# A change to a kernel

A Trainium2 kernel in raw Bass. Each change is traced through the code before it is run; then its result is given, and at the end why.

## The inputs

From the reference program:

~~~python
D_MODEL = 1024
BATCH = 1
SEQ = 256
DEPTH = 1
CTX_LEN = 256
GRID_W = 64
N_HEADS = 8
HEAD_DIM = 64
D_ATTN = N_HEADS * 2 * HEAD_DIM
D_HYENA = D_MODEL
SHORT_CONV = 3
FILTER_EMB = 33
FILTER_ORDER = 64
DECAY_TARGET = 1e-2
FAST_DECAY_PCT = 0.3
SLOW_DECAY_PCT = 1.5
D_FF = 2816
ROPE_THETA = 10000.0
Q_BLOCK = 128
N_MOD = 9
N_PROJ = 3 * D_HYENA + 3 * D_ATTN + 2 * D_MODEL
SPLITS = (3 * D_HYENA, 3 * D_HYENA + D_ATTN, 3 * D_HYENA + 2 * D_ATTN, 3 * D_HYENA + 3 * D_ATTN)
EPS = 1e-6
RWKV_HEAD = 64
RWKV_HEADS = 8
RWKV_DIM = RWKV_HEADS * RWKV_HEAD
W_LORA = 64
A_LORA = 64
G_LORA = 128
DECAY_SCALE = math.exp(-0.5)
LNX_EPS = 64e-5
ATT_HEADS = 8
ATT_KV_HEADS = 2
ATT_HEAD = 64
ATT_DIM = ATT_HEADS * ATT_HEAD
KV_DIM = ATT_KV_HEADS * ATT_HEAD
WINDOW = 128
BLOCK = 128
NEG_INF = -1e30
N_EXPERTS = 16
CAPACITY_FACTOR = 2
EXPERT_FF = 1024
NORM_EPS = 1e-6
RWKV_COLS = 3 * RWKV_DIM + G_LORA + 2 * W_LORA + 2 * A_LORA
_drawn_inputs = setup_inputs
def setup_inputs(seed=0):
    out = dict(first_inputs(seed))
    for name, value in second_inputs(seed + 1).items():
        if name != "x":
            out[name + "_2"] = value
    return out
def setup_inputs(seed=0):
    import zlib
    import numpy as np
    out = dict(_drawn_inputs(seed))
    spreads = {}
    factors = {'norm_g': 3.218,
     'hy_conv_b': 47.46,
     'filt_b1': 5.152,
     'filt_b2': 4.894,
     'filt_b3': 3.166,
     'filt_freq': 8.0,
     'lambda_q1': 5.025,
     'lambda_k1': 7.134,
     'subln_g': 92.349,
     'w_up_f_2': 3.54,
     'w_up_b_2': 3.886,
     'k_k_2': 200.0,
     'ln_x_b_2': 7.825,
     'attn_sink_2': 14.864,
     'a_up_f_2': 2.703,
     'a_up_b_2': 2.935,
     'k_a_2': 3.783,
     'ln_x_w_2': 2.955}
    for name, (base, spread) in spreads.items():
        noise = np.random.default_rng([zlib.crc32(name.encode()), seed]).standard_normal(out[name].shape)
        drawn = base * np.exp(spread * noise) if base else spread * noise
        out[name] = jnp.asarray(drawn.astype(out[name].dtype))
    for name, factor in factors.items():
        out[name] = (out[name] * factor).astype(out[name].dtype)
    return out
~~~

## The kernel

This version passes the check below. Parts that the changes do not touch are left out, as marked.

~~~python
import math
import numpy as np
import concourse.bass as bass
from concourse import mybir
from contextlib import ExitStack
P = 128
D = 1024
T = 256
KD = D // P
D_FF = 2816
FT = D_FF // P
N_MOD = 9
HEADS = 8
N_EXP = 16
CAP = 2 * T // N_EXP
FFT = 2 * T
SLAB = 16 * P
RING = 4
EX_RING = 16
GROUP = 4
N_GROUPS = N_EXP // GROUP
LAM_INIT = 0.8 - 0.6 * math.exp(-0.3 * 0)
DECAY_SCALE = math.exp(-0.5)
EPS = 1e-6
LNX_EPS = 64e-5
RW_TILES = [13, 14, 4, 5, 6, 7, 0, 1, 2, 3, 8, 9, 10, 11, 12]
US_K, US_R, US_V, US_G = 2, 6, 10, 14
COLS = [("b_ada", 72), ("g", 48), ("cw0", 24), ("cw1", 24), ("cw2", 24), ("cb", 24), ("hyb", 8), ("subg", 1),
# ... lines 29 to 33 left out
    COL0[_n] = _at
    _at += _c
N_COLS = _at
DENSE = [("ada_head", 8), ("ffn1_in", FT + 28), ("ffn1_out", 11), ("z", 12), ("qk", 8), ("v", 4), ("gates", 8),
         ("hyout", 4), ("daout", 4), ("wo", 4), ("ffn2_in", FT), ("ffn2_out", 11), ("rwkv", 18.5 + 8)]
N_DENSE = int(math.ceil(sum(n for _, n in DENSE)))
def _rot(n, banks=(0, 1, 2, 3)):
    return {b: len(range(i, n, len(banks))) for i, b in enumerate(banks)}
STAGES = [("mlp", {5: 3}), ("lam", {7: 1}), ("w4", _rot(8)), ("knorm", {5: 1}), ("kdft", _rot(10)),
          ("ada_head", {7: 2, 6: 2}), ("ffn1_in", {0: 11, 1: 11, 2: 11, 3: 11, 7: 7, 6: 7}), ("ffn1_out", _rot(8)),
          ("z", _rot(24)), ("qk", {**_rot(16), 5: 8, 6: 8}), ("ut", {5: 2, 6: 2}), ("v", _rot(16)),
          ("uspec", {0: 2, 1: 2, 2: 2, 3: 2}), ("yinv", _rot(8)), ("gates", _rot(16)),
          ("att", {0: 8, 1: 8, 2: 8, 3: 8, 5: 8, 6: 8, 7: 8}), ("onorm", {5: 1, 0: 1, 1: 1, 2: 1, 3: 1}),
          ("hyout", _rot(8)), ("daout", _rot(8)), ("wo", _rot(8)),
# ... lines 48 to 56 left out
FILLS = {}
# ... lines 58 to 62 left out
def constants():
# ... lines 64 to 71 left out
    decay = np.exp(-t * np.abs(deltas)).astype(f32)
# ... lines 73 to 83 left out
    fwd = np.concatenate([re, im, alt], axis=1)
    bwd = np.concatenate([re, -im, alt], axis=1)
    bwd[0] = 0.0
    fk = np.concatenate([fwd, bwd], axis=0)
    out["FK"] = fk.reshape(4, P, 5 * P).transpose(1, 0, 2).reshape(P, 20 * P).astype(f32)
    inv = np.concatenate([2 * re.T, 2 * im.T], axis=0) / FFT
    inv[0] = 1.0 / FFT
    inv[T] = last / FFT
# ... lines 92 to 114 left out
    for half in range(2):
        for par in range(2):
# ... lines 117 to 134 left out
N_SMALL = 4 * P + 1 + 64 + CAP + 4
N_MASKS = 2 * 4 * P + 14 * P + 2 * T
def blocks(w):
    k, n = w.shape
    return w.reshape(k // P, P, n // P, P).transpose(2, 0, 1, 3)
def slabs(b):
    b = b.reshape(-1, P, P)
    pad = -len(b) % 16
    if pad:
        b = np.concatenate([b, np.zeros((pad, P, P), b.dtype)])
    return b.reshape(-1, 16, P, P).transpose(0, 2, 1, 3).reshape(-1, P, SLAB)
def wide(w, n=256):
    return w.reshape(KD, P, -1, n).transpose(2, 1, 0, 3).reshape(-1, P, KD * n)
def k_pairs(w):
    return w.reshape(KD // 2, 2, P, D).transpose(0, 2, 1, 3).reshape(KD // 2, P, SLAB)
def cols(v):
    return v.reshape(-1, P).T
def pad_rows(v):
    return np.concatenate([v, np.zeros((P - v.shape[0], v.shape[1]), v.dtype)], axis=0)
def lay_out(inp):
    g = {k: np.asarray(v) for k, v in inp.items()}
    ada = np.stack([k_pairs(g["w_ada"][0][:, m * D:m * D + D]) for m in range(N_MOD)])
    def ffn_in(w):
        b = blocks(w)
        return np.stack([b[:FT], b[FT:]], axis=1)
    f1 = ffn_in(g["w_ff_in"][0, 0])
    mixed = []
    for i in range(5):
        mixed += [ada[2 + i], slabs(f1[4 * i:4 * i + 4])]
    mixed += [ada[7], ada[8], slabs(f1[20:22])]
    w_in = g["w_in"][0]
    w2 = g["w_in_2"][0]
    b2 = blocks(w2)
    order = [h for j in range(4) for h in (j, 4 + j)]
    qcols = np.concatenate([np.arange(1920 + 64 * h, 1920 + 64 * h + 64) for h in order])
# ... lines 170 to 173 left out
        blocks(g["w_proj_rwkv_2"][0]).reshape(-1, P, P), blocks(g["w_proj_attn_2"][0][arows]).reshape(-1, P, P),
        blocks(g["w_out_2"][0]).reshape(-1, P, P)])
    dense = np.concatenate([
        ada[0], ada[1], *mixed, slabs(blocks(g["w_ff_out"][0, 0])), slabs(blocks(w_in[:, :5 * D])),
        wide(w_in[:, 5 * D:6 * D]), slabs(blocks(w_in[:, 6 * D:])), slabs(blocks(g["w_hy_out"][0])),
        slabs(blocks(g["w_da_out"][0])), slabs(blocks(g["w_o"][0])), slabs(ffn_in(g["w_ff_in"][0, 1])),
        slabs(blocks(g["w_ff_out"][0, 1])), slabs(second)])
    assert dense.shape == (N_DENSE, P, SLAB), dense.shape
    gate, up, down = (np.stack([k_pairs(w) for w in g[n][0]]).reshape(N_GROUPS, GROUP, KD // 2, P, SLAB).swapaxes(1, 2)
                      for n in ("exp_w_gate_2", "exp_w_up_2", "exp_w_down_2"))
    gate_up = np.stack([gate, up], axis=2).reshape(N_GROUPS, -1, P, SLAB)
    experts = np.concatenate([gate_up, down.reshape(N_GROUPS, -1, P, SLAB)], axis=1).reshape(-1, P, SLAB)
    xT = g["x"][0].T.reshape(KD, P, T)
    cT = g["ctx"][0].T.reshape(KD, P, T)
    tokens = np.concatenate([xT, cT], axis=2).transpose(1, 0, 2).reshape(P, KD * 2 * T)
    cond = np.stack([cols(g["c"][0]), cols(g["c_ctx"])], axis=2).reshape(P, KD * 2)
    def mu(v):
        return v.reshape(15, P)[RW_TILES].T
# ... lines 192 to 207 left out
    filt = np.concatenate([w1, g["filt_w2"][0], g["filt_w3"][0]], axis=1)
    lora = np.concatenate([
        np.concatenate([g["w_up_f_2"][0], g["w_up_b_2"][0]], axis=0),
        np.concatenate([g["a_up_f_2"][0], g["a_up_b_2"][0]], axis=0), g["g_up_2"][0]], axis=1)
    router = g["w_router_2"][0].reshape(KD, P, N_EXP).transpose(1, 0, 2).reshape(P, KD * N_EXP)
    out = {"dense": dense, "experts": experts, "tokens": tokens, "cond": cond, "cols": cc, "filt": filt,
           "w4": g["filt_w4"][0], "lora": lora, "router": router}
    out.update(constants())
    return {k: np.ascontiguousarray(v) for k, v in out.items()}
_ARRAYS = ["dense", "experts", "tokens", "cond", "cols", "filt", "w4", "lora", "router", "zT", "decay", "Fu", "FK",
           "Finv", "rope", "small", "headbc", "masks"]
def build(nc, dram, out_dram):
    fp32 = mybir.dt.float32
    ALU = mybir.AluOpType
    ACT = mybir.ActivationFunctionType
    AXX = mybir.AxisListType.X
    mult, add, sub, mx_op, mn_op = ALU.mult, ALU.add, ALU.subtract, ALU.max, ALU.min
    ds = bass.ds
    ctx = ExitStack()
    with ctx:
        def sb(name, shape):
            return ctx.enter_context(nc.sbuf_tensor(name, shape, fp32))
        def sem(name):
            return ctx.enter_context(nc.semaphore(name))
        PAGE = 2048
        N_PAGES = 23
        arena = sb("arena", [P, N_PAGES * PAGE])
        def page(at, words, a=None):
            lo = int(at * PAGE)
            v = arena[:, lo:lo + words]
            return v if a is None else v.rearrange("p (n a) -> p n a", a=a)
        ring = [page(i, SLAB, P) for i in range(RING)]
        ring_wide = [page(i, SLAB, 256) for i in range(RING)]
        ring_flat = [page(i, SLAB) for i in range(RING)]
        EX_PAGES = [*range(11, 23), *range(RING)]
# ... lines 243 to 245 left out
        router = sb("router", [P, KD * N_EXP])
        mods = sb("mods", [P, N_MOD * KD * 2])
        cond = sb("cond", [P, KD * 2])
# ... lines 249 to 251 left out
        sd = sb("sd", [P, 512])
# ... lines 253 to 255 left out
        filt = page(20, 3 * 64)[0:64]
        zT = page(20.25, T)[0:33]
        fh = sb("fh", [64, 4 * T])
        tiny = sb("tiny", [P, 64])
        def c(name, j=0, n=1):
            return col_sb[:, COL0[name] + j:COL0[name] + j + n]
# ... lines 262 to 273 left out
        cond_v = cond_s[:, :].rearrange("p (k r) -> p k r", r=32)
# ... lines 275 to 278 left out
        def mod(m, r):
            return mods_v[:, m, :, r]
        def g(i):
            return c("g", 8 * i, 8)
        X = page(4, 4096, 512)
        h1 = page(6, 4096, 512)
        hid1 = page(8, FT * 512, 512)
        y1 = page(14, 4096, 512)
        hfil = page(8, 4096, 1024)
        habs = page(10, 4096, 1024)
        FK = page(12, 20 * P, 5 * P)
        decay = page(13.5, 2048, 1024)
        w4 = page(14.5, 2048)
        Kspec = page(16, 5 * 1024, 1024)
        Fu = page(18.5, 1024, 512)
        Finv = page(19, 1024, 256)
        rope = page(19.5, 512, 256)
# ... lines 296 to 301 left out
        Y = page(12, 4096, 1024)
# ... lines 303 to 305 left out
        gates = page(12, 4096, 256)
# ... lines 307 to 317 left out
        lora = page(17, 1024)
# ... lines 319 to 322 left out
        US = page(8, 15 * 256, 256)
# ... lines 324 to 341 left out
        QQ = page(15, 4096, 128)
        KT = page(17, 2048, 128)
        BT = page(18, 2048, 128)
        AM = page(19, 8192, 512)
        XT = page(4, 2048, 128)
# ... lines 347 to 349 left out
        NL = page(10.5, 1024, 128)
# ... lines 351 to 369 left out
        OH = page(10, 1024, 512)
        OHW = page(8, 1024, 512)
        OHT = page(10.5, 1024, 256)
# ... lines 373 to 383 left out
        ps = [ctx.enter_context(nc.psum_tensor(f"bank{i}", [P, 512], fp32)) for i in range(8)]
        slab_loaded = [sem(f"slab_loaded{i}") for i in range(RING)]
        slab_started = sem("slab_started")
        ex_loaded = [sem(f"ex_loaded{i}") for i in range(EX_RING)]
        ex_started = sem("ex_started")
        full = [sem(f"full{i}") for i in range(8)]
        evac = [sem(f"evac{i}") for i in range(8)]
        consts_in = sem("consts_in")
        filters_in = sem("filters_in")
        tokens_in = sem("tokens_in")
        spectra_in = sem("spectra_in")
        masks_in = sem("masks_in")
        eps_set = sem("eps_set")
        cond_zero = sem("cond_zero")
# ... lines 398 to 404 left out
        router_in = sem("router_in")
# ... lines 406 to 442 left out
        SCATTER = (2, 3, 5, 6)
        def take(pe, stage, b, k):
            v = FILLS[stage][b] + k
            if not (isinstance(v, int) and v == 0):
                pe.wait_ge(evac[b], v)
        def got(eng, stage, b, k):
            eng.wait_ge(full[b], FILLS[stage][b] + k + 1)
        def evacuated(eng, stage, b, k):
            eng.wait_ge(evac[b], FILLS[stage][b] + k + 1)
        class Steps:
            def __init__(self, eng, s):
                self.eng, self.s, self.n = eng, s, 0
            def do(self, ins):
                self.n += 1
                ins.then_inc(self.s, 1)
            def settle(self):
                self.eng.wait_ge(self.s, self.n)
        class Stream:
            def __init__(self, eng, loaded, started, slots, n):
                self.eng, self.loaded, self.started, self.slots, self.n = eng, loaded, started, slots, n
                self.slab, self.at, self.turn = 0, 0, 0
            def block(self):
                first = self.at == 0
                if first:
                    s = self.slab % self.n
                    self.eng.wait_ge(self.loaded[s], 16 * (self.slab // self.n + 1) + self.turn)
                blk_ap = self.slots[self.slab % self.n][:, self.at, :]
                self.at = (self.at + 1) % 16
                if self.at == 0:
                    self.slab += 1
                return blk_ap, first
            def whole(self, slots):
                assert self.at == 0
                s = self.slab % self.n
                self.eng.wait_ge(self.loaded[s], 16 * (self.slab // self.n + 1) + self.turn)
                self.slab += 1
                return slots[s]
            def loop(self, i, per):
                assert self.at == 0 and per % self.n == 0
                self.turn = i * (16 * per // self.n)
            def end_loop(self, per, turns):
                self.turn = 0
                self.slab += per * (turns - 1)
        @block.sync
        def _(sp):
# ... lines 488 to 502 left out
            for j in range(EX_RING):
                if j == EX_RING - RING:
                    sp.wait_ge(h_ready, 5)
                sp.dma_start(ex_flat[j], dram["experts"][j]).then_inc(ex_loaded[j], 16)
            with sp.Fori(1, 12 * N_EXP // EX_RING) as i:
                for j in range(EX_RING):
# ... lines 509 to 539 left out
        def _(pe):
            mm = nc.tensor.matmul
            st = Stream(pe, slab_loaded, slab_started, ring, RING)
            def product(out, k_tiles, rhs, last_sem=None):
                for k in range(k_tiles):
                    w, first = st.block()
                    ins = mm(out, lhsT=w, rhs=rhs(k), start=k == 0, stop=k == k_tiles - 1)
                    if first:
                        ins.then_inc(slab_started, 1)
                if last_sem is not None:
                    ins.then_inc(last_sem, 1)
            def stat(r, j, n):
                pe.wait_ge(sq_ready, 8 * r + j + 1)
                if j == 0 and r > 0:
                    pe.wait_ge(evac[4], r)
                mm(ps[4][:, 0:n], lhsT=ones, rhs=sq_v[:, j % 2, 0:n], start=j == 0, stop=j == 7)\
                    .then_inc(sq_used if j < 7 else full[4], 1)
            def tiles(stage, count, k_tiles, rhs, n=T, after=None):
                for t in range(count):
                    b = t % 4
                    take(pe, stage, b, t // 4)
                    product(ps[b][:, 0:n], k_tiles, rhs, full[b])
                    if after:
                        after(t)
            def ada_sums(stage, k):
                take(pe, stage, 7, k)
                for kp in range(KD // 2):
                    slab = st.whole(ring_flat)
                    for q_ in range(4):
                        half, par = q_ // 2, q_ % 2
                        ins = mm(ps[7][32 * q_:32 * q_ + 32, :], lhsT=cond_v[:, 2 * kp + par, :],
                                 rhs=slab[:, par * D + half * 512:par * D + half * 512 + 512],
                                 start=kp == 0, stop=kp == KD // 2 - 1)
                        if q_ == 0:
                            ins.then_inc(slab_started, 1)
                ins.then_inc(full[7], 1)
            def ada_columns(stage, k, k_rows):
                evacuated(pe, stage, 7, k_rows)
                take(pe, stage, 6, k)
                for j in range(4):
                    ins = mm(ps[6][:, 4 * j:4 * j + 4], lhsT=ada_rows[:, j * P:j * P + P], rhs=adasel,
                             start=True, stop=True)
                ins.then_inc(full[6], 1)
# ... lines 583 to 595 left out
            for j in range(KD):
                stat(0, j, 512)
            pe.wait_ge(sin_ready, 3)
            pe.wait_ge(spectra_in, 16 * 6)
            for n in range(8):
                tt, qq = n % 2, n // 2
                take(pe, "w4", n % 4, n // 4)
                mm(ps[n % 4][:, :], lhsT=fh[:, tt * P:tt * P + P], rhs=w4[0:64, qq * 512:qq * 512 + 512],
                   start=True, stop=True).then_inc(full[n % 4], 1)
            pe.wait_ge(cond_ready, 1)
            for k in range(2):
                ada_sums("ada_head", k)
                ada_columns("ada_head", k, k)
            pe.wait_ge(habs_ready, 8)
            take(pe, "knorm", 5, 0)
            for ct in range(KD):
                for kt in range(4):
                    ins = mm(ps[5][:, ct:ct + 1], lhsT=habs[:, kt, ct * P:ct * P + P],
                             rhs=nobwd0 if kt == 2 else ones[:, 0:1], start=kt == 0, stop=kt == 3)
            ins.then_inc(full[5], 1)
            for n in range(10):
                take(pe, "kdft", n % 4, n // 4)
                for kt in range(4):
                    ins = mm(ps[n % 4][:, :], lhsT=FK[:, kt, (n // 2) * P:(n // 2) * P + P],
                             rhs=hfil[:, kt, (n % 2) * 512:(n % 2) * 512 + 512], start=kt == 0, stop=kt == 3)
                ins.then_inc(full[n % 4], 1)
            def ffn(stage, r, src, hid, n, with_ada):
                def pair(q_, use):
                    for b in (2 * (q_ % 2), 2 * (q_ % 2) + 1):
                        take(pe, stage + "_in", b, use)
                        product(ps[b][:, 0:n], KD, lambda k: src[:, k, 0:n], full[b])
                per = 8 if with_ada else 4
                with pe.Fori(0, 5) as i:
                    st.loop(i, per)
                    if with_ada:
                        ada_sums(stage + "_in", i)
                    for q_ in range(4):
                        pair(q_, i * 2 + q_ // 2)
                        if with_ada and q_ == 0:
                            ada_columns(stage + "_in", i, i)
                st.end_loop(per, 5)
                if with_ada:
                    for k in (5, 6):
                        ada_sums(stage + "_in", k)
                        ada_columns(stage + "_in", k, k)
                pair(0, 10)
                pair(1, 10)
                evacuated(pe, stage + "_in", 1, 10)
                evacuated(pe, stage + "_in", 3, 10)
                tiles(stage + "_out", KD, FT, lambda k: hid[:, k, 0:n], n,
                      lambda t: stat(r, t - 1, n) if t else None)
                stat(r, KD - 1, n)
            pe.wait_ge(h_ready, 1)
            ffn("ffn1", 1, h1, hid1, 512, True)
            for j in range(KD):
                stat(2, j, 512)
            pe.wait_ge(h_ready, 2)
            tiles("z", 24, KD, lambda k: h1[:, k, 0:T])
            def rotate(n):
                evacuated(pe, "qk", n % 4, n // 4)
                take(pe, "qk", 5 + n % 2, n // 2)
                mm(ps[5 + n % 2][:, 0:T], lhsT=perm, rhs=raw_v[:, n % 2, :], start=True, stop=True)\
                    .then_inc(full[5 + n % 2], 1)
# ... lines 659 to 673 left out
            for s in range(4):
                slot = st.slab % RING
                pe.wait_ge(slab_loaded[slot], 16 * (st.slab // RING + 1))
                for tt in range(4):
                    n = 4 * s + tt
                    take(pe, "v", tt, s)
                    for k in range(KD):
                        ins = mm(ps[tt][:, 0:256], lhsT=h1[:, k, tt * P:tt * P + P], rhs=ring_wide[slot][:, k, :],
                                 start=k == 0, stop=k == KD - 1)
                        if tt == 0 and k == 0:
                            ins.then_inc(slab_started, 1)
                    ins.then_inc(full[tt], 1)
                st.slab += 1
# ... lines 687 to 704 left out
            tiles("gates", 16, KD, lambda k: h1[:, k, 0:T])
            def scores(hd):
                for qb in range(2):
                    for m in range(2):
                        b = 2 * m + qb
                        take(pe, "att", b, hd)
                        mm(ps[b][:, :], lhsT=q_sb[64 * m:64 * m + 64, hd, qb * P:qb * P + P],
                           rhs=kT[64 * m:64 * m + 64, hd, :], start=True, stop=True).then_inc(full[b], 1)
# ... lines 713 to 786 left out
            def to_tokens(b, k, src):
                take(pe, "toks", b, k)
                for j in range(4):
                    ins = nc.tensor.transpose(ps[b][:, j * P:j * P + P], src(j), ident)
                ins.then_inc(full[b], 1)
# ... lines 792 to 925 left out
            def band_scores(n):
                j, par = n // 2, n % 2
                b = n % 4
                take(pe, "batt", b, n // 4)
                for qb in range(2):
                    ins = mm(ps[b][:, qb * T:qb * T + T], lhsT=qa[64 * par:64 * par + 64, j, qb * P:qb * P + P],
                             rhs=qa[64 * par:64 * par + 64, 4, :], start=True, stop=True)
                ins.then_inc(full[b], 1)
# ... lines 934 to 1002 left out
            ex = Stream(pe, ex_loaded, ex_started, ex_flat, EX_RING)
            def group_product(banks, kp, lhs):
                slab = [ex.whole(ex_flat) for _ in range(GROUP)]
                for par in range(2):
                    for half in range(2):
                        for e in range(GROUP):
                            ins = mm(ps[banks[half]][32 * e:32 * e + 32, :], lhsT=lhs[:, 2 * kp + par, CAP * e:CAP * e + CAP],
                                     rhs=slab[e][:, par * D + half * 512:par * D + half * 512 + 512],
                                     start=kp == 0 and par == 0, stop=kp == KD // 2 - 1 and par == 1)
                            if par == half == e == 0:
                                ins.then_inc(ex_started, GROUP)
                        if kp == KD // 2 - 1 and par == 1:
                            ins.then_inc(full[banks[half]], 1)
# ... lines 1016 to 1057 left out
        def _(act):
            A = nc.scalar.activation
            act.dma_start(filt, dram["filt"]).then_inc(filters_in, 16)
            act.dma_start(zT, dram["zT"]).then_inc(filters_in, 16)
            act.dma_start(w4[0:64, :], dram["w4"]).then_inc(spectra_in, 16)
            act.dma_start(page(13.5, 2048), dram["decay"]).then_inc(spectra_in, 16)
            act.dma_start(page(12, 20 * P), dram["FK"]).then_inc(spectra_in, 16)
            act.dma_start(page(18.5, 1024), dram["Fu"]).then_inc(spectra_in, 16)
            act.dma_start(page(19, 1024), dram["Finv"]).then_inc(spectra_in, 16)
            act.dma_start(page(19.5, 512), dram["rope"]).then_inc(spectra_in, 16)
            act.dma_start(router[:, :], dram["router"]).then_inc(router_in, 16)
            def square(r, j, src, n):
                if j >= 2:
                    act.wait_ge(sq_used, 7 * r + j - 1)
                elif r:
                    act.wait_ge(full[4], r)
                A(sq_v[:, j % 2, 0:n], src, ACT.Square).then_inc(sq_ready, 1)
            def root(r, n):
                act.wait_ge(full[4], r + 1)
                A(sd[:, 0:n], ps[4][:, 0:n], ACT.Sqrt, bias=eps[:, 0:1], scale=1.0 / D).then_inc(evac[4], 1)
            act.wait_ge(consts_in, 48)
            act.wait_ge(cond_zero, 1)
            A(cond_v[:, :, 0:2], cond[:, :].rearrange("p (k r) -> p k r", r=2), ACT.Silu).then_inc(cond_ready, 1)
            for n in range(3):
                act.wait_ge(arg_ready, n + 1)
# ... lines 1083 to 1087 left out
                square(0, j, X[:, j, :], 512)
            act.wait_ge(eps_set, 2)
            root(0, 512)
            for n in range(8):
                tt, qq = n % 2, n // 2
                kt, lo = (qq // 2) * 2 + tt, (qq % 2) * 512
                evacuated(act, "w4", n % 4, n // 4)
                A(habs[:, kt, lo:lo + 512], hfil[:, kt, lo:lo + 512], ACT.Abs).then_inc(habs_ready, 1)
            for n in range(10):
                got(act, "kdft", n % 4, n // 4)
                A(Kspec[:, n // 2, (n % 2) * 512:(n % 2) * 512 + 512], ps[n % 4][:, :], ACT.Copy)\
                    .then_inc(evac[n % 4], 1)
            def ffn(stage, r, y, n):
                def gate(q_, use):
                    b = 2 * (q_ % 2)
                    got(act, stage + "_in", b, use)
                    act.wait_ge(evac[b + 1], FILLS[stage + "_in"][b + 1] + use)
                    A(sil_v[:, q_ % 2, 0:n], ps[b][:, 0:n], ACT.Silu).then_inc(evac[b], 1)
                with act.Fori(0, 5) as i:
                    for q_ in range(4):
                        gate(q_, i * 2 + q_ // 2)
                gate(0, 10)
                gate(1, 10)
                leave(stage + "_out", r, y, n)
            def leave(stage, r, y, n):
                for t in range(KD):
                    got(act, stage, t % 4, t // 4)
                    A(y[:, t, 0:n], ps[t % 4][:, 0:n], ACT.Copy).then_inc(evac[t % 4], 1)
                    evacuated(act, stage, t % 4, t // 4)
                    square(r, t, y[:, t, 0:n], n)
                root(r, n)
            ffn("ffn1", 1, y1, 512)
            for j in range(KD):
                act.wait_ge(x_ready, 1 + j // 4)
                square(2, j, X[:, j, :], 512)
            root(2, 512)
            for n in range(24):
                got(act, "z", n % 4, n // 4)
                A((x0, u, zv)[n // 8][:, n % 8, :], ps[n % 4][:, 0:T], ACT.Identity, bias=c("cb", n),
                  scale=c("cw1", n)).then_inc(z_scaled, 1)
            for n in range(16):
# ... lines 1129 to 1131 left out
                if n >= 8:
                    A(kT[:, n - 8, T:2 * T], ps[n % 4][:, T:2 * T], ACT.Copy)
                A(raw_v[:, n % 2, :], ps[n % 4][:, 0:T], ACT.Copy).then_inc(evac[n % 4], 1)
            for n in range(16):
                s, tt = n // 4, n % 4
                got(act, "v", tt, s)
                A(vtok[:, tt, s * 256:s * 256 + 256], ps[tt][:, 0:256], ACT.Copy).then_inc(evac[tt], 1)
            act.wait_ge(y_ready, 4)
            act.dma_start(page(18.5, HEADS * P)[0:HEADS], dram["headbc"]).then_inc(headbc_in, 16)
            act.wait_ge(kn_ready, 1)
            for ct in range(KD):
                got(act, "yinv", ct % 4, ct // 4)
                A(yc[:, ct, :], ps[ct % 4][:, 0:T], ACT.Copy, scale=tiny[:, 8 + ct:9 + ct]).then_inc(evac[ct % 4], 1)
            for n in range(16):
                got(act, "gates", n % 4, n // 4)
                A(gates[:, n, :], ps[n % 4][:, 0:T], ACT.Sigmoid).then_inc(evac[n % 4], 1)
            def exps(hd):
                act.wait_ge(nm_ready, hd + 1)
                o = 4 * (hd % 2)
                for b in range(4):
                    A(prob[:, o + b, :], ps[b][:, :], ACT.Exp, bias=tiny[:, 16 + o + b:17 + o + b],
                      scale=0.125, accum_out=tiny[:, 24 + o + b:25 + o + b]).then_inc(evac[b], 1)
            exps(0)
            for hd in range(HEADS):
# ... lines 1156 to 1160 left out
                got(act, "att", 7, hd)
                A(oT[:, hd, :], ps[7][:, 0:T], ACT.Copy).then_inc(evac[7], 1)
                evacuated(act, "att", 7, hd)
                A(osq[:, hd, :], oT[:, hd, :], ACT.Square).then_inc(osq_ready, 1)
# ... lines 1165 to 1168 left out
            act.wait_ge(mix_ready, 1)
            act.dma_start(masks, dram["masks"]).then_inc(masks_in, 16)
            act.dma_start(lora, dram["lora"][:, 0:1024]).then_inc(masks_in, 16)
            act.dma_start(g_up, dram["lora"][:, 1024:1536]).then_inc(masks_in, 16)
            for j in range(KD):
                act.wait_ge(x_ready, 3 + j // 4)
# ... lines 1175 to 1242 left out
            def band_exps(n):
                act.wait_ge(nm_ready, HEADS + n + 1)
                o, head = 2 * (n % 2), n // 2 + 4 * (n % 2)
                for qb in range(2):
                    A(bp[:, o + qb, :], bs[:, o + qb, :], ACT.Exp, bias=tiny[:, 16 + o + qb:17 + o + qb],
                      accum_out=tiny[:, 20 + o + qb:21 + o + qb])
                A(tiny[:, 24 + o:26 + o], tiny[:, 16 + o:18 + o], ACT.Exp, bias=c("sink", head)).then_inc(es_ready, 1)
# ... lines 1250 to 1293 left out
        def _(dve):
            V = nc.vector
# ... lines 1296 to 1298 left out
            def inverse_root(r, n):
                dve.wait_ge(evac[4], r + 1)
                do(V.reciprocal(rstd[:, 0:n], sd[:, 0:n]))
# ... lines 1302 to 1314 left out
            def residual(y, parts, src, dst, n):
                settle()
                for half in range(2):
                    js = slice(4 * half, 4 * half + 4)
                    for j in range(4 * half, 4 * half + 4):
                        for lo, hi, gn_ in parts:
                            do(stt(y[:, j, lo:hi], y[:, j, lo:hi], gn_[:, j:j + 1], rstd[:, lo:hi], mult, mult))
                    settle()
                    tt_(dst[:, js, 0:n], src[:, js, 0:n], y[:, js, 0:n], add).then_inc(x_ready, 1)
            TWO_PI_HI, TWO_PI_LO = 6.28125, 2 * math.pi - 6.28125
            ROUND = 1.5 * 2.0 ** 23
            PI = 3.1415925
            dve.wait_ge(consts_in, 48)
            for n in range(3):
# ... lines 1329 to 1340 left out
                ts_(a, a, PI, -PI, mn_op, mx_op).then_inc(arg_ready, 1)
            tt_(tiny[0:64, 0:2], c("lam", 0, 2)[0:64], c("lam", 2, 2)[0:64], mult).then_inc(prod_ready, 1)
            evacuated(dve, "lam", 7, 0)
            do(stt(tiny[:, 4:5], tiny[:, 3:4], LAM_INIT, tiny[:, 2:3], sub, sub))
            inverse_root(0, 512)
            dve.wait_ge(spectra_in, 96)
            for n in range(8):
                tt, qq = n % 2, n // 2
                kt, lo = (qq // 2) * 2 + tt, (qq % 2) * 512
                got(dve, "w4", n % 4, n // 4)
                tt_(hfil[:, kt, lo:lo + 512], ps[n % 4][:, :], decay[:, tt, lo:lo + 512], mult).then_inc(evac[n % 4], 1)
            def ada_sums(stage, k):
                got(dve, stage, 7, k)
                V.tensor_copy(ada_rows[:, :], ps[7][:, :]).then_inc(evac[7], 1)
            def ada_columns(stage, k, m):
                got(dve, stage, 6, k)
                tt_(mods[:, :].rearrange("p (m h j r) -> p m j h r", m=N_MOD, h=2, r=2)[:, m, :, :, :],
                    ps[6][:, 0:16].rearrange("p (m j h r) -> p m j h r", m=1, h=2, r=2),
                    c("b_ada", 0, 72).rearrange("p (m h j) -> p m j h", m=N_MOD, h=2)[:, m, :, :].unsqueeze(4)
                    .to_broadcast([P, 1, 4, 2, 2]), add).then_inc(evac[6], 1)
# ... lines 1361 to 1372 left out
            def ffn_in(stage, hid, n, with_ada):
                def up(q_, use, at):
                    b = 2 * (q_ % 2)
                    dve.wait_ge(evac[b], FILLS[stage + "_in"][b] + use + 1)
                    got(dve, stage + "_in", b + 1, use)
                    tt_(hid[:, at, 0:n], sil_v[:, q_ % 2:q_ % 2 + 1, 0:n], ps[b + 1][:, 0:n].unsqueeze(1), mult)\
                        .then_inc(evac[b + 1], 1)
                with dve.Fori(0, 5) as i:
                    if with_ada:
                        ada_sums(stage + "_in", i)
                    for q_ in range(4):
                        up(q_, i * 2 + q_ // 2, ds(i * 4 + q_, 1))
                        if with_ada and q_ == 0:
                            ada_columns(stage + "_in", i, ds(i + 2, 1))
                if with_ada:
                    for k in (5, 6):
                        ada_sums(stage + "_in", k)
                        ada_columns(stage + "_in", k, slice(k + 2, k + 3))
                up(0, 10, slice(20, 21))
                up(1, 10, slice(21, 22))
            ffn_in("ffn1", hid1, 512, True)
            evacuated(dve, "ffn1_in", 6, 6)
            for r in range(2):
                do(stt(gain_v[:, 2 + r, :], mod(2, r), 0.5, g(1), mult, mult))
                do(stt(gain_v[:, r, :], mod(4, r), 1.0, g(2), add, mult))
# ... lines 1398 to 1407 left out
                if n >= 16:
                    evacuated(dve, "z", b, n // 4)
                    tt_(u[:, n - 16, :], u[:, n - 16, :], dst, mult).then_inc(u_ready, 1)
            for n in range(16):
                b = 5 + n % 2
                dst = q_sb[:, n, :] if n < 8 else kT[:, n - 8, 0:T]
                got(dve, "qk", b, n // 2)
# ... lines 1415 to 1421 left out
            for n in range(4):
                kt, half = n // 2, n % 2
                got(dve, "ut", 5 + half, kt)
                V.tensor_copy(utok[:, kt, half * 512:half * 512 + 512], ps[5 + half][:, :]).then_inc(evac[5 + half], 1)
            for i in range(4):
                j, half = i // 2, i % 2
# ... lines 1428 to 1434 left out
                do(tt_(Y[:, j, o], ps[br][:, :], Kspec[:, j, o], mult))
                tt_(Y[:, 2 + j, o], ps[br][:, :], Kspec[:, 2 + j, o], mult).then_inc(evac[br], 1)
                got(dve, "uspec", bi, j)
                do(tt_(rt, ps[bi][:, :], Kspec[:, 2 + j, o], mult))
# ... lines 1439 to 1449 left out
            def maxima(hd):
                o = 4 * (hd % 2)
                for b in range(4):
                    got(dve, "att", b, hd)
                    do(V.tensor_reduce(tiny[:, 16 + o + b:17 + o + b], ps[b][:, :], AXX, mx_op))
                settle()
                ts_(tiny[:, 16 + o:20 + o], tiny[:, 16 + o:20 + o], -0.125, None, mult).then_inc(nm_ready, 1)
# ... lines 1457 to 1488 left out
            def gated_add(stage, dst, gts):
                for t in range(KD):
                    got(dve, stage, t % 4, t // 4)
                    settle()
                    tt_(rt[:, 0:T], ps[t % 4][:, 0:T], gts[:, KD + t, :], mult).then_inc(evac[t % 4], 1)
                    evacuated(dve, stage, t % 4, t // 4)
                    ins = tt_(dst[:, t, :], dst[:, t, :], rt[:, 0:T], add)
                    if t < KD - 1:
                        do(ins)
                ins.then_inc(mix_ready, 1)
# ... lines 1499 to 1660 left out
            def band_maxima(n):
                b, o, head = n % 4, 2 * (n % 2), n // 2 + 4 * (n % 2)
                got(dve, "batt", b, n // 4)
                stt(bs[:, o:o + 2, :], dist, 2.0 ** -(head + 1), ps[b][:, :].rearrange("p (q n) -> p q n", n=T), mult, add)\
                    .then_inc(evac[b], 1)
                evacuated(dve, "batt", b, n // 4)
                do(V.tensor_reduce(tiny[:, 16 + o:18 + o], bs[:, o:o + 2, :], AXX, mx_op))
                settle()
                ts_(tiny[:, 16 + o:18 + o], tiny[:, 16 + o:18 + o], c("sink", head), -1.0, mx_op, mult)\
                    .then_inc(nm_ready, 1)
# ... lines 1671 to 1773 left out
def kernel(**inputs):
    import concourse.bacc as bacc
    from concourse.bass_utils import run_bass_kernel_spmd
    nc = bacc.Bacc("TRN2", target_bir_lowering=False, num_devices=1)
    laid = lay_out(inputs)
    dram = {n: nc.dram_tensor(f"{n}_dram", laid[n].shape, mybir.dt.from_np(laid[n].dtype), kind="ExternalInput").ap()
            for n in _ARRAYS}
    out = nc.dram_tensor("out_dram", (P, KD * T), mybir.dt.float32, kind="ExternalOutput").ap()
    build(nc, dram, out)
    r = run_bass_kernel_spmd(nc, [{f"{n}_dram": laid[n] for n in _ARRAYS}], core_ids=[0])
    y = r.results[0]["out_dram"].reshape(P, KD, T)
    return np.ascontiguousarray(y.transpose(2, 1, 0).reshape(1, T, D))
~~~

## The check

Each version is built for the chip and then run in the instruction-level simulator with its race detector on. The run must end, and the outputs must be finite and agree with the reference within bounds. A version can fail by a data race, a semaphore race, a deadlock, NaN or inf, wrong values, a read of memory that it has not written, or a refusal by the build. The simulator fills memory that was never written with NaN and refuses most reads of bytes that still belong to an earlier tile.

## Change 1, to the kernel above

~~~diff
--- before.py
+++ after.py
@@ -34,14 +34,14 @@
     COL0[_n] = _at
     _at += _c
 N_COLS = _at
-DENSE = [("ada_head", 8), ("ffn1_in", FT + 28), ("ffn1_out", 11), ("z", 12), ("qk", 8), ("v", 4), ("gates", 8),
+DENSE = [("ada_head", 8), ("ffn1_in", FT + 20), ("ffn1_out", 11), ("z", 12 + 8), ("qk", 8), ("v", 4), ("gates", 8),
          ("hyout", 4), ("daout", 4), ("wo", 4), ("ffn2_in", FT), ("ffn2_out", 11), ("rwkv", 18.5 + 8)]
 N_DENSE = int(math.ceil(sum(n for _, n in DENSE)))
 def _rot(n, banks=(0, 1, 2, 3)):
     return {b: len(range(i, n, len(banks))) for i, b in enumerate(banks)}
-STAGES = [("mlp", {5: 3}), ("lam", {7: 1}), ("w4", _rot(8)), ("knorm", {5: 1}), ("kdft", _rot(10)),
-          ("ada_head", {7: 2, 6: 2}), ("ffn1_in", {0: 11, 1: 11, 2: 11, 3: 11, 7: 7, 6: 7}), ("ffn1_out", _rot(8)),
-          ("z", _rot(24)), ("qk", {**_rot(16), 5: 8, 6: 8}), ("ut", {5: 2, 6: 2}), ("v", _rot(16)),
+STAGES = [("mlp", {5: 3}), ("lam", {7: 1}), ("w4", _rot(8)), ("knorm", {5: 1}),
+          ("ada_head", {7: 2, 6: 2}), ("ffn1_in", {0: 11, 1: 11, 2: 11, 3: 11, 7: 5, 6: 5}), ("ffn1_out", _rot(8)),
+          ("kdft", _rot(10)), ("z", {**_rot(24), 7: 2, 6: 2}), ("qk", {**_rot(16), 5: 8, 6: 8}), ("ut", {5: 2, 6: 2}), ("v", _rot(16)),
           ("uspec", {0: 2, 1: 2, 2: 2, 3: 2}), ("yinv", _rot(8)), ("gates", _rot(16)),
           ("att", {0: 8, 1: 8, 2: 8, 3: 8, 5: 8, 6: 8, 7: 8}), ("onorm", {5: 1, 0: 1, 1: 1, 2: 1, 3: 1}),
           ("hyout", _rot(8)), ("daout", _rot(8)), ("wo", _rot(8)),
@@ -84,8 +84,9 @@
     fwd = np.concatenate([re, im, alt], axis=1)
     bwd = np.concatenate([re, -im, alt], axis=1)
     bwd[0] = 0.0
-    fk = np.concatenate([fwd, bwd], axis=0)
-    out["FK"] = fk.reshape(4, P, 5 * P).transpose(1, 0, 2).reshape(P, 20 * P).astype(f32)
+    fk = np.concatenate([fwd, bwd], axis=0).reshape(4, P, 5 * P).transpose(1, 0, 2).astype(f32)
+    out["FK"] = fk[:, :, :4 * P].reshape(P, 16 * P)
+    out["FKalt"] = fk[:, :, 4 * P:].reshape(P, 4 * P)
     inv = np.concatenate([2 * re.T, 2 * im.T], axis=0) / FFT
     inv[0] = 1.0 / FFT
     inv[T] = last / FFT
@@ -160,9 +161,12 @@
     f1 = ffn_in(g["w_ff_in"][0, 0])
     mixed = []
     for i in range(5):
-        mixed += [ada[2 + i], slabs(f1[4 * i:4 * i + 4])]
-    mixed += [ada[7], ada[8], slabs(f1[20:22])]
+        for q in range(4):
+            mixed += [ada[2 + i][q:q + 1], slabs(f1[4 * i + q:4 * i + q + 1])]
+    mixed += [slabs(f1[20:22])]
     w_in = g["w_in"][0]
+    zs, late = slabs(blocks(w_in[:, :3 * D])), np.concatenate([ada[7], ada[8]])
+    z = [a[i:i + 1] for i in range(12) for a in (zs, late) if i < len(a)]
     w2 = g["w_in_2"][0]
     b2 = blocks(w2)
     order = [h for j in range(4) for h in (j, 4 + j)]
@@ -174,7 +178,7 @@
         blocks(g["w_proj_rwkv_2"][0]).reshape(-1, P, P), blocks(g["w_proj_attn_2"][0][arows]).reshape(-1, P, P),
         blocks(g["w_out_2"][0]).reshape(-1, P, P)])
     dense = np.concatenate([
-        ada[0], ada[1], *mixed, slabs(blocks(g["w_ff_out"][0, 0])), slabs(blocks(w_in[:, :5 * D])),
+        ada[0], ada[1], *mixed, slabs(blocks(g["w_ff_out"][0, 0])), *z, slabs(blocks(w_in[:, 3 * D:5 * D])),
         wide(w_in[:, 5 * D:6 * D]), slabs(blocks(w_in[:, 6 * D:])), slabs(blocks(g["w_hy_out"][0])),
         slabs(blocks(g["w_da_out"][0])), slabs(blocks(g["w_o"][0])), slabs(ffn_in(g["w_ff_in"][0, 1])),
         slabs(blocks(g["w_ff_out"][0, 1])), slabs(second)])
@@ -214,7 +218,7 @@
            "w4": g["filt_w4"][0], "lora": lora, "router": router}
     out.update(constants())
     return {k: np.ascontiguousarray(v) for k, v in out.items()}
-_ARRAYS = ["dense", "experts", "tokens", "cond", "cols", "filt", "w4", "lora", "router", "zT", "decay", "Fu", "FK",
+_ARRAYS = ["dense", "experts", "tokens", "cond", "cols", "filt", "w4", "lora", "router", "zT", "decay", "Fu", "FK", "FKalt",
            "Finv", "rope", "small", "headbc", "masks"]
 def build(nc, dram, out_dram):
     fp32 = mybir.dt.float32
@@ -284,11 +288,12 @@
         h1 = page(6, 4096, 512)
         hid1 = page(8, FT * 512, 512)
         y1 = page(14, 4096, 512)
-        hfil = page(8, 4096, 1024)
+        hfil = page(20, 4096, 1024)
         habs = page(10, 4096, 1024)
-        FK = page(12, 20 * P, 5 * P)
-        decay = page(13.5, 2048, 1024)
-        w4 = page(14.5, 2048)
+        FK = page(22, 16 * P, 4 * P)
+        FK_alt = page(13.5, 4 * P, P)
+        decay = page(8, 2048, 1024)
+        w4 = page(9, 2048)
         Kspec = page(16, 5 * 1024, 1024)
         Fu = page(18.5, 1024, 512)
         Finv = page(19, 1024, 256)
@@ -391,6 +396,7 @@
         consts_in = sem("consts_in")
         filters_in = sem("filters_in")
         tokens_in = sem("tokens_in")
+        decay_in = sem("decay_in")
         spectra_in = sem("spectra_in")
         masks_in = sem("masks_in")
         eps_set = sem("eps_set")
@@ -561,18 +567,19 @@
                     product(ps[b][:, 0:n], k_tiles, rhs, full[b])
                     if after:
                         after(t)
-            def ada_sums(stage, k):
-                take(pe, stage, 7, k)
-                for kp in range(KD // 2):
-                    slab = st.whole(ring_flat)
-                    for q_ in range(4):
-                        half, par = q_ // 2, q_ % 2
-                        ins = mm(ps[7][32 * q_:32 * q_ + 32, :], lhsT=cond_v[:, 2 * kp + par, :],
-                                 rhs=slab[:, par * D + half * 512:par * D + half * 512 + 512],
-                                 start=kp == 0, stop=kp == KD // 2 - 1)
-                        if q_ == 0:
-                            ins.then_inc(slab_started, 1)
-                ins.then_inc(full[7], 1)
+            def ada_sums(stage, k, kp):
+                if kp == 0:
+                    take(pe, stage, 7, k)
+                slab = st.whole(ring_flat)
+                for q_ in range(4):
+                    half, par = q_ // 2, q_ % 2
+                    ins = mm(ps[7][32 * q_:32 * q_ + 32, :], lhsT=cond_v[:, 2 * kp + par, :],
+                             rhs=slab[:, par * D + half * 512:par * D + half * 512 + 512],
+                             start=kp == 0, stop=kp == KD // 2 - 1)
+                    if q_ == 0:
+                        ins.then_inc(slab_started, 1)
+                if kp == KD // 2 - 1:
+                    ins.then_inc(full[7], 1)
             def ada_columns(stage, k, k_rows):
                 evacuated(pe, stage, 7, k_rows)
                 take(pe, stage, 6, k)
@@ -596,7 +603,7 @@
             for j in range(KD):
                 stat(0, j, 512)
             pe.wait_ge(sin_ready, 3)
-            pe.wait_ge(spectra_in, 16 * 6)
+            pe.wait_ge(decay_in, 32)
             for n in range(8):
                 tt, qq = n % 2, n // 2
                 take(pe, "w4", n % 4, n // 4)
@@ -604,7 +611,8 @@
                    start=True, stop=True).then_inc(full[n % 4], 1)
             pe.wait_ge(cond_ready, 1)
             for k in range(2):
-                ada_sums("ada_head", k)
+                for kp in range(KD // 2):
+                    ada_sums("ada_head", k, kp)
                 ada_columns("ada_head", k, k)
             pe.wait_ge(habs_ready, 8)
             take(pe, "knorm", 5, 0)
@@ -613,12 +621,14 @@
                     ins = mm(ps[5][:, ct:ct + 1], lhsT=habs[:, kt, ct * P:ct * P + P],
                              rhs=nobwd0 if kt == 2 else ones[:, 0:1], start=kt == 0, stop=kt == 3)
             ins.then_inc(full[5], 1)
-            for n in range(10):
-                take(pe, "kdft", n % 4, n // 4)
-                for kt in range(4):
-                    ins = mm(ps[n % 4][:, :], lhsT=FK[:, kt, (n // 2) * P:(n // 2) * P + P],
-                             rhs=hfil[:, kt, (n % 2) * 512:(n % 2) * 512 + 512], start=kt == 0, stop=kt == 3)
-                ins.then_inc(full[n % 4], 1)
+            def filter_spectrum(tiles_):
+                for n in tiles_:
+                    take(pe, "kdft", n % 4, n // 4)
+                    for kt in range(4):
+                        part = FK_alt[:, kt, :] if n // 2 == 4 else FK[:, kt, (n // 2) * P:(n // 2) * P + P]
+                        ins = mm(ps[n % 4][:, :], lhsT=part, rhs=hfil[:, kt, (n % 2) * 512:(n % 2) * 512 + 512],
+                                 start=kt == 0, stop=kt == 3)
+                    ins.then_inc(full[n % 4], 1)
             def ffn(stage, r, src, hid, n, with_ada):
                 def pair(q_, use):
                     for b in (2 * (q_ % 2), 2 * (q_ % 2) + 1):
@@ -627,17 +637,13 @@
                 per = 8 if with_ada else 4
                 with pe.Fori(0, 5) as i:
                     st.loop(i, per)
+                    for q_ in range(4):
+                        if with_ada:
+                            ada_sums(stage + "_in", i, q_)
+                        pair(q_, i * 2 + q_ // 2)
                     if with_ada:
-                        ada_sums(stage + "_in", i)
-                    for q_ in range(4):
-                        pair(q_, i * 2 + q_ // 2)
-                        if with_ada and q_ == 0:
-                            ada_columns(stage + "_in", i, i)
+                        ada_columns(stage + "_in", i, i)
                 st.end_loop(per, 5)
-                if with_ada:
-                    for k in (5, 6):
-                        ada_sums(stage + "_in", k)
-                        ada_columns(stage + "_in", k, k)
                 pair(0, 10)
                 pair(1, 10)
                 evacuated(pe, stage + "_in", 1, 10)
@@ -647,10 +653,18 @@
                 stat(r, KD - 1, n)
             pe.wait_ge(h_ready, 1)
             ffn("ffn1", 1, h1, hid1, 512, True)
+            pe.wait_ge(spectra_in, 16 * 5)
+            filter_spectrum(range(4))
             for j in range(KD):
                 stat(2, j, 512)
+            filter_spectrum(range(4, 10))
             pe.wait_ge(h_ready, 2)
-            tiles("z", 24, KD, lambda k: h1[:, k, 0:T])
+            def late_ada(t):
+                if t % 2 and t < 16:
+                    ada_sums("z", t // 8, t // 2 % 4)
+                if t in (9, 17):
+                    ada_columns("z", t // 9 - 1, t // 9 - 1)
+            tiles("z", 24, KD, lambda k: h1[:, k, 0:T], T, late_ada)
             def rotate(n):
                 evacuated(pe, "qk", n % 4, n // 4)
                 take(pe, "qk", 5 + n % 2, n // 2)
@@ -1059,13 +1073,8 @@
             A = nc.scalar.activation
             act.dma_start(filt, dram["filt"]).then_inc(filters_in, 16)
             act.dma_start(zT, dram["zT"]).then_inc(filters_in, 16)
-            act.dma_start(w4[0:64, :], dram["w4"]).then_inc(spectra_in, 16)
-            act.dma_start(page(13.5, 2048), dram["decay"]).then_inc(spectra_in, 16)
-            act.dma_start(page(12, 20 * P), dram["FK"]).then_inc(spectra_in, 16)
-            act.dma_start(page(18.5, 1024), dram["Fu"]).then_inc(spectra_in, 16)
-            act.dma_start(page(19, 1024), dram["Finv"]).then_inc(spectra_in, 16)
-            act.dma_start(page(19.5, 512), dram["rope"]).then_inc(spectra_in, 16)
-            act.dma_start(router[:, :], dram["router"]).then_inc(router_in, 16)
+            act.dma_start(w4[0:64, :], dram["w4"]).then_inc(decay_in, 16)
+            act.dma_start(page(8, 2048), dram["decay"]).then_inc(decay_in, 16)
             def square(r, j, src, n):
                 if j >= 2:
                     act.wait_ge(sq_used, 7 * r + j - 1)
@@ -1088,15 +1097,22 @@
                 square(0, j, X[:, j, :], 512)
             act.wait_ge(eps_set, 2)
             root(0, 512)
+            act.dma_start(page(22, 16 * P), dram["FK"]).then_inc(spectra_in, 16)
+            act.dma_start(page(13.5, 4 * P), dram["FKalt"]).then_inc(spectra_in, 16)
+            act.dma_start(page(18.5, 1024), dram["Fu"]).then_inc(spectra_in, 16)
+            act.dma_start(page(19, 1024), dram["Finv"]).then_inc(spectra_in, 16)
+            act.dma_start(page(19.5, 512), dram["rope"]).then_inc(spectra_in, 16)
+            act.dma_start(router[:, :], dram["router"]).then_inc(router_in, 16)
             for n in range(8):
                 tt, qq = n % 2, n // 2
                 kt, lo = (qq // 2) * 2 + tt, (qq % 2) * 512
                 evacuated(act, "w4", n % 4, n // 4)
                 A(habs[:, kt, lo:lo + 512], hfil[:, kt, lo:lo + 512], ACT.Abs).then_inc(habs_ready, 1)
-            for n in range(10):
-                got(act, "kdft", n % 4, n // 4)
-                A(Kspec[:, n // 2, (n % 2) * 512:(n % 2) * 512 + 512], ps[n % 4][:, :], ACT.Copy)\
-                    .then_inc(evac[n % 4], 1)
+            def filter_spectrum(tiles_):
+                for n in tiles_:
+                    got(act, "kdft", n % 4, n // 4)
+                    A(Kspec[:, n // 2, (n % 2) * 512:(n % 2) * 512 + 512], ps[n % 4][:, :], ACT.Copy)\
+                        .then_inc(evac[n % 4], 1)
             def ffn(stage, r, y, n):
                 def gate(q_, use):
                     b = 2 * (q_ % 2)
@@ -1117,10 +1133,12 @@
                     square(r, t, y[:, t, 0:n], n)
                 root(r, n)
             ffn("ffn1", 1, y1, 512)
+            filter_spectrum(range(4))
             for j in range(KD):
                 act.wait_ge(x_ready, 1 + j // 4)
                 square(2, j, X[:, j, :], 512)
             root(2, 512)
+            filter_spectrum(range(4, 10))
             for n in range(24):
                 got(act, "z", n % 4, n // 4)
                 A((x0, u, zv)[n // 8][:, n % 8, :], ps[n % 4][:, 0:T], ACT.Identity, bias=c("cb", n),
@@ -1343,7 +1361,7 @@
             evacuated(dve, "lam", 7, 0)
             do(stt(tiny[:, 4:5], tiny[:, 3:4], LAM_INIT, tiny[:, 2:3], sub, sub))
             inverse_root(0, 512)
-            dve.wait_ge(spectra_in, 96)
+            dve.wait_ge(decay_in, 32)
             for n in range(8):
                 tt, qq = n % 2, n // 2
                 kt, lo = (qq // 2) * 2 + tt, (qq % 2) * 512
@@ -1378,20 +1396,16 @@
                     tt_(hid[:, at, 0:n], sil_v[:, q_ % 2:q_ % 2 + 1, 0:n], ps[b + 1][:, 0:n].unsqueeze(1), mult)\
                         .then_inc(evac[b + 1], 1)
                 with dve.Fori(0, 5) as i:
+                    for q_ in range(4):
+                        if with_ada and q_ == 3:
+                            ada_sums(stage + "_in", i)
+                        up(q_, i * 2 + q_ // 2, ds(i * 4 + q_, 1))
                     if with_ada:
-                        ada_sums(stage + "_in", i)
-                    for q_ in range(4):
-                        up(q_, i * 2 + q_ // 2, ds(i * 4 + q_, 1))
-                        if with_ada and q_ == 0:
-                            ada_columns(stage + "_in", i, ds(i + 2, 1))
-                if with_ada:
-                    for k in (5, 6):
-                        ada_sums(stage + "_in", k)
-                        ada_columns(stage + "_in", k, slice(k + 2, k + 3))
+                        ada_columns(stage + "_in", i, ds(i + 2, 1))
                 up(0, 10, slice(20, 21))
                 up(1, 10, slice(21, 22))
             ffn_in("ffn1", hid1, 512, True)
-            evacuated(dve, "ffn1_in", 6, 6)
+            evacuated(dve, "ffn1_in", 6, 4)
             for r in range(2):
                 do(stt(gain_v[:, 2 + r, :], mod(2, r), 0.5, g(1), mult, mult))
                 do(stt(gain_v[:, r, :], mod(4, r), 1.0, g(2), add, mult))
@@ -1408,6 +1422,10 @@
                 if n >= 16:
                     evacuated(dve, "z", b, n // 4)
                     tt_(u[:, n - 16, :], u[:, n - 16, :], dst, mult).then_inc(u_ready, 1)
+                if n in (7, 15):
+                    ada_sums("z", n // 8)
+                if n in (9, 17):
+                    ada_columns("z", n // 9 - 1, slice(6 + n // 9, 7 + n // 9))
             for n in range(16):
                 b = 5 + n % 2
                 dst = q_sb[:, n, :] if n < 8 else kT[:, n - 8, 0:T]
~~~

### Trace

1. The hunks, in order.
 - Tables: `ffn1_in` becomes FT + 20 slabs and `z` 12 + 8. `kdft` moves after `ffn1_out`. Banks 7 and 6 get 5 fills in `ffn1_in` and 2 in `z`.
 - Host: FK is split into `FK` (16 blocks) and `FKalt` (4). `mixed` interleaves ada and FFN slabs, and `z` interleaves ada[7] and ada[8].
 - `_ARRAYS`: `FKalt` is added.
 - Arena: hfil goes to page 20, FK to 22, FK_alt to 13.5, decay to 8, w4 to 9.
 - A new semaphore `decay_in`.
 - PE: `ada_sums` takes kp, and the w4 wait becomes decay_in 32. `filter_spectrum` runs after ffn1. The ada work is spread inside ffn, and `late_ada` runs in z.
 - ACT: two early DMAs on decay_in, five later ones on spectra_in plus router. `filter_spectrum` runs in two parts.
 - DVE: decay_in wait, ada order in `ffn_in`, wait index 4, and new z steps at n = 7, 15, 9, 17.

2. Slab counts. ffn1_in has 5 * 8 + 2 = 42 slabs, and FT + 20 = 42. A pair consumes 2 * 8 = 16 blocks, one slab, so ada, f1, ada, f1 matches `ada_sums(.., q_)` followed by `pair`. `per` = 8 is a multiple of RING = 4. z holds 12 + 8 = 20. The host order is zs0, late0, zs1, late1 and so on; PE takes late0 after t = 1, late7 after t = 15, then zs8 to zs11. The streams agree.

3. Arena. decay is 8 to 9, w4 9 to 10, habs 10 to 12, all later overwritten by hid1 (8 to 13.5). Does hid1 overwrite w4 or habs too early? `up` waits full of an ffn1_in bank, issued by PE after the w4 and knorm matmuls, and matmuls complete in program order. decay is read by DVE itself, earlier, by instructions whose evac increments PE takes before those ffn1_in products. FK_alt is 13.5 to 13.75, beyond hid1 and below y1 at 14. FK is 2048 words, exactly page 22, the last of 23. hfil is 20 to 22, over filt and zT; DVE writes it after `got(dve, "w4", ...)`, and PE's w4 matmuls follow `sin_ready` 3, which follows the last filter product. Other users of pages 20 to 22 are among left-out lines. Nothing printed collides.

4. DMA counts. decay_in gets 2 * 16 = 32, the waited value. spectra_in gets FK, FKalt, Fu, Finv and rope, 5 * 16 = 80 = `16 * 5`. Later DVE readers of rope follow PE through `full`, and PE passed the spectra wait. The Trainium skill page on DMA says only the full increment means the data has landed, and both waits are on full sums. These close.

5. kdft fills. On banks 0 to 3 the order is w4, ffn1_in, ffn1_out, kdft, z on both PE and ACT. n = 4 takes evac for n = 0, which ACT gives before its squares. PE does tiles 0 to 3, then stat 2, then 4 to 9; ACT does 0 to 3, squares, root, 4 to 9. No cycle.

6. ffn ada, trip i. PE: take bank 7 at kp 0, full[7] at kp 3, pair 3, then `ada_columns` waits evac[7]. DVE: up 0 to 2, copy bank 7, up 3, columns. At i = 4 the fifth fill ends both, so `evacuated(dve, "ffn1_in", 6, 4)` asks for the fifth increment. DVE's next ada_rows write follows its own got of full[6] for the preceding columns, which follows the PE read. Closed.

7. z sums. PE `ada_sums("z", t // 8, t // 2 % 4)`: t = 1, 3, 5, 7 give k = 0, kp 0 to 3; t = 9 to 15 give k = 1. DVE copies at n = 7 with k = 0 and at n = 15 with k = 1. These match.

8. z columns. PE: `if t in (9, 17): ada_columns("z", t // 9 - 1, t // 9 - 1)`. At t = 9, 9 // 9 - 1 = 0. At t = 17, 17 // 9 = 1, so the index is again 0, not 1. DVE: `ada_columns("z", n // 9 - 1, slice(6 + n // 9, 7 + n // 9))`: n = 9 gives k 0, slice 7:8; n = 17 gives k 0, slice 7:8 again. Does something else order the second set?

9. ada_rows at t = 17. PE waits evac[7] >= F7 + 0 + 1, already met by the copy at n = 7. The copy at n = 15 brings evac[7] to F7 + 2, which PE does not ask for. The newest other wait is `take(pe, "z", 1, 4)` for tile 17, evac[1] >= F1 + 4, which covers tile 13 only. DVE's tile 13 work precedes its n = 15 copy, so nothing orders that write of ada_rows before PE's read as lhsT. This is an unordered write and read of SBUF.

10. Bank 6 at t = 17. PE `take("z", 6, 0)` is met by the earlier stages. The first evacuation, at n = 9, is reached through tile 13, if DVE evacuates z as the printed tail suggests; the evac line itself is left out. On the other side, DVE at n = 17 does `got(dve, "z", 6, 0)`, full[6] >= F6 + 1, met since t = 9. PE increments full[1] for tile 17 inside `product`, before its column matmuls, so DVE can read ps[6] while PE writes it. The Trainium skill's PSUM page says two engines on one bank and quadrant at once raise a collision and give wrong data. Again nothing orders the pair.

11. Consequence for mods. Slice 8:9 is never written: the loop gives m = 2 to 6, the head stage presumably 0 and 1 (lines left out), z gives 7 twice. A later read of modulation 8, the ninth of N_MOD, would find unwritten bytes. That read comes long after z. The totals on evac[6] and full[6] are still two each, so there is no deadlock.

12. Weighing. The slab layout, page moves, DMA sums and kdft order hold in the printed lines. The fault is `// 9 - 1` yielding 0 at 17. It leaves ada_rows and bank 6 unordered between PE and DVE in the z stage, on every schedule as a missing order. The unwritten modulation 8 is certain too but is met later. The forecast is a data race reported first, with an unwritten read or NaN as the alternative.

Verdict before the run: it fails with a data race (chance of passing: 2 in 100).

### Result

The version failed with a data race.

~~~text
RaceCondition: Single-core race (core 0)
READ(sd) without proper synchronization with prior op WRITE(sd) which is DVE instruction #192, but this READ is only synchronized with DVE instructions through #187.
Prior Instruction I-6680 : DVE TensorCopy wait:S[full7]>=10 out=[dt.float32@sd_set:[[512, 128], [1, 512]]] in=[dt.float32@bank7_set:[[512, 128], [1, 512]]]  update:S[evac7]++1
Current Instruction I-1216 :  PE Matmult wait:S[evac6]>=7 out=[dt.float32@bank6_set:[[512, 128], [1, 4]]] in=[dt.float32@small_set+609:[[613, 128], [1, 4]], dt.float32@sd_set:[[512, 128], [1, 128]]] start_tensor_calc=True stop_tensor_calc=True tile_size=(128, 128) tile_position=(0, 0) 
~~~

## Trying a fix

Steps 8 and 9 found this. The READ of sd with wait evac6>=7 is PE's `ada_columns` at t = 17, taking bank 6 as fill 0. The prior WRITE, full7>=10, is DVE's second z copy. Both engines need index 1 at 17, and DVE needs slice 8:9.

~~~diff
--- before.py
+++ after.py
@@ -664,5 +664,5 @@
                     ada_sums("z", t // 8, t // 2 % 4)
                 if t in (9, 17):
-                    ada_columns("z", t // 9 - 1, t // 9 - 1)
+                    ada_columns("z", t // 16, t // 16)
             tiles("z", 24, KD, lambda k: h1[:, k, 0:T], T, late_ada)
             def rotate(n):
@@ -1426,5 +1426,5 @@
                     ada_sums("z", n // 8)
                 if n in (9, 17):
-                    ada_columns("z", n // 9 - 1, slice(6 + n // 9, 7 + n // 9))
+                    ada_columns("z", n // 16, slice(7 + n // 16, 8 + n // 16))
             for n in range(16):
                 b = 5 + n % 2
~~~

Division by 16 gives 0 at 9 and 1 at 17. PE then waits for the n = 15 copy and the n = 9 evacuation, DVE waits for the second fill of bank 6, and modulation 8 is written. The copy at n = 15 needs only the sums issued after t = 15, so no cycle arises. Totals stay unchanged. The remaining risk is a left-out reader of modulation 7 or 8 before z, or a left-out user of the moved pages. Chance of passing: 85 in 100.

The patched version passed the check.

The run confirms the two edits together; neither was run alone, and the patched version was not run on a chip. They cure the fault and give up no part of the change: the waits added at t = 17 are the ones the data needs. The forecast's "needs only the sums" is too narrow: before its n = 15 copy DVE also passes `got(dve, "z", 6, 0)` from n = 9. PE meets that after t = 9, so no cycle arises.

## Why change 1 failed

The rule comes from the message: a read of what another engine wrote needs synchronization that covers the prior write, here a wait. Before the change, each `ada_columns` followed its own `ada_sums` with the same k, so its wait on bank 7 always named the newest copy.

A chip would be harmed: the Trainium skill's overview calls unsynchronized concurrent access to one memory a real hazard, and in any case DVE writes slice 7:8 twice and 8:9 never. The chip outcome was not run.

The trace in hindsight. The trace's forecast was right. Step 8 decided it with the repeated index, and step 9 found the reported pair; both hold.

The result does not report step 10's bank 6 overlap or step 11's unwritten modulation 8; the patched version has neither. Step 3 rested on left-out users of pages 20 to 22, step 10 on the left-out evacuation of z on DVE, and step 11 on left-out head-stage slices; the patched version changes none of these.

To carry over. When work from a counted loop is spread over another loop's trips, evaluate each derived index at every trip that fires, on both engines. A repeated index turns the later wait into one already met, and both sides can agree on it without a deadlock.
